# A change to a kernel

A Trainium2 kernel in Tile for eight cores. Each change is traced through the code before it is run; then its result is given, and at the end why.

## The inputs

From the reference program:

~~~python
D_MODEL = 1024
BATCH = 1
SEQ = 1024
DEPTH = 1
PLE_DIM = 256
HG_HEADS = 4
HG_DK = 128
HG_DV = 128
HG_KW = HG_HEADS * HG_DK
HG_VW = HG_HEADS * HG_DV
HG_CHUNK = 64
FOX_HEADS = 8
FOX_DH = 64
FOX_W = FOX_HEADS * FOX_DH
FOX_BLOCK = 128
D_FF = ((-(-8 * D_MODEL // 3) + 255) // 256) * 256
EPS = 1e-6
OFF_HG_Q = 0
OFF_HG_F = OFF_HG_Q + HG_KW
OFF_HG_I = OFF_HG_F + HG_KW
OFF_HG_G = OFF_HG_I + HG_VW
OFF_FOX_Q = OFF_HG_G + HG_VW
OFF_FOX_K = OFF_FOX_Q + FOX_W
OFF_FOX_V = OFF_FOX_K + FOX_W
OFF_FOX_F = OFF_FOX_V + FOX_W
OFF_GATE = OFF_FOX_F + FOX_HEADS
IN_COLS = OFF_GATE + 2 * D_MODEL
kernel_name = "hgrn2_fox_gated_hybrid"
_drawn_inputs = setup_float32
def setup_float32(seed: int = 0) -> dict:
    key = jax.random.key(0)
    ks = jax.random.split(key, 24)
    f32 = jnp.float32
    def w(k, shape, fan_in):
        return jax.random.normal(k, shape, f32) * (fan_in ** -0.5)
    def gain(k, shape):
        return 1.0 + 0.02 * jax.random.normal(k, shape, f32)
    return {
        "x": jax.random.normal(ks[0], (BATCH, SEQ, D_MODEL), f32),
        "p": jax.random.normal(ks[1], (DEPTH, BATCH, SEQ, PLE_DIM), f32),
        "norm_mix_g": gain(ks[2], (DEPTH, D_MODEL)),
        "w_in": w(ks[3], (DEPTH, D_MODEL, IN_COLS), D_MODEL),
        "hg_lb_logits": 0.1 * jax.random.normal(ks[4], (DEPTH + 1, HG_KW), f32),
        "hg_onorm_g": gain(ks[5], (DEPTH, HG_DV)),
        "fox_f_bias": jax.random.uniform(ks[6], (DEPTH, FOX_HEADS), f32, minval=1.0, maxval=4.0),
        "fox_q_norm_g": gain(ks[7], (DEPTH, FOX_DH)),
        "fox_k_norm_g": gain(ks[8], (DEPTH, FOX_DH)),
        "w_branch_a": w(ks[9], (DEPTH, HG_VW, D_MODEL), HG_VW),
        "w_branch_b": w(ks[10], (DEPTH, FOX_W, D_MODEL), FOX_W),
        "w_out": w(ks[11], (DEPTH, D_MODEL, D_MODEL), D_MODEL),
        "norm_ffn_g": gain(ks[12], (DEPTH, D_MODEL)),
        "w_ffn_gate": w(ks[13], (DEPTH, D_MODEL, D_FF), D_MODEL),
        "w_ffn_up": w(ks[14], (DEPTH, D_MODEL, D_FF), D_MODEL),
        "w_ffn_down": w(ks[15], (DEPTH, D_FF, D_MODEL), D_FF),
        "norm_ple_g": gain(ks[16], (DEPTH, D_MODEL)),
        "w_ple_gate": w(ks[17], (DEPTH, D_MODEL, D_MODEL), D_MODEL),
        "w_ple_proj": w(ks[18], (DEPTH, PLE_DIM, D_MODEL), PLE_DIM),
    }
def setup_float32(seed=0):
    import zlib
    import numpy as np
    out = dict(_drawn_inputs(seed))
    spreads = {}
    factors = {'norm_mix_g': 5.052,
     'hg_lb_logits': 8.0,
     'hg_onorm_g': 7.57,
     'fox_q_norm_g': 8.0,
     'fox_k_norm_g': 8.0,
     'norm_ffn_g': 14.751,
     'norm_ple_g': 200.0,
     'w_ple_gate': 22.848,
     'p': 8.0,
     'w_ple_proj': 8.0}
    for name, (base, spread) in spreads.items():
        noise = np.random.default_rng([zlib.crc32(name.encode()), seed]).standard_normal(out[name].shape)
        drawn = base * np.exp(spread * noise) if base else spread * noise
        out[name] = __import__('jax').numpy.asarray(drawn.astype(out[name].dtype))
    for name, factor in factors.items():
        out[name] = (out[name] * factor).astype(out[name].dtype)
    return out
def setup_inputs():
    return {k: jnp.asarray(v).astype(jnp.bfloat16) for k, v in setup_float32(0).items()}
~~~

## The kernel

This version passes the check below.

~~~python
import numpy as np
import ml_dtypes
import concourse.bass as bass
import concourse.tile as tile
from concourse import mybir
from concourse.replica_groups import PhysicalAddress, get_dma_mask_from_physical, logical_to_physical_core_id
BF = mybir.dt.bfloat16
FH = mybir.dt.float16
F32 = mybir.dt.float32
U8 = mybir.dt.uint8
AF = mybir.ActivationFunctionType
ALU = mybir.AluOpType
AX = mybir.AxisListType
EPS = 1e-6
def input_shard_spec():
    return {}
def _tables():
    i = np.arange(128)
    s, t = i[:, None], i[None, :]
    neg = -1e30
    idn = np.eye(128, dtype=np.float32)
    mask_n = np.where(t > s, neg, 0.0)
    mask_t = np.where(t < s, neg, 0.0)
    bfc = np.concatenate([idn, mask_n, mask_t], 1).astype(ml_dtypes.bfloat16)
    fhc = idn.astype(np.float16)
    tri = (s <= t).astype(np.float32)
    f32c = np.concatenate([tri, np.ones((128, 128), np.float32)], 1)
    m8 = (s // 16 == t // 16) & (s % 16 < 8) & (t % 16 >= 8)
    d8 = (s // 8 == t // 8) & (s <= t)
    u8c = np.concatenate([m8, d8], 1).astype(np.uint8)
    half = (np.arange(8) >= 4).astype(np.float32).reshape(1, 8)
    return bfc, fhc, f32c, u8c, half
def kernel(tc, ins, outs):
    nc = tc.nc
    V, S, P, T = nc.vector, nc.scalar, nc.gpsimd, nc.tensor
    pid = nc.partition_id()
    half = pid // 4
    oth = ((pid + 4) % 8) // 4
    head = pid % 4
    out = outs[0]
    D = bass.ds
    x = ins["x"][0]
    w_in = ins["w_in"][0]
    bfc_d, fhc_d, f32c_d, u8c_d, half_d = [nc.inline_tensor(a, name=n) for a, n in zip(_tables(), ["c_bf", "c_fh", "c_f32", "c_u8", "c_half"])]
    from contextlib import ExitStack
    st = ExitStack()
    with st:
        const = st.enter_context(tc.tile_pool(name="const", bufs=1))
        ring = st.enter_context(tc.tile_pool(name="ring", bufs=10))
        ps = st.enter_context(tc.tile_pool(name="ps", bufs=1, space=bass.MemoryType.PSUM))
        mix = ExitStack()
        mx = mix.enter_context(tc.tile_pool(name="mix", bufs=1, side="right"))
        early = ExitStack()
        ea = early.enter_context(tc.tile_pool(name="early", bufs=1))
        def psm():
            return ps.tile([128, 512], F32, name="m", tag="m", bufs=5)
        def pst(dt=FH):
            return ps.tile([128, 8, 128], dt, name="t", tag="t", bufs=2)
        bfc = const.tile([128, 384], BF, name="bfc")
        fhc = const.tile([128, 128], FH, name="fhc")
        f32c = const.tile([128, 256], F32, name="f32c")
        u8c = const.tile([128, 256], U8, name="u8c")
        halfc = const.tile([128, 1], F32, name="halfc")
        gainr = const.tile([26, 128], BF, name="gainr")
        gain = const.tile([128, 26], F32, name="gain")
        xo = const.tile([128, 1024], BF, name="xo")
        po = const.tile([128, 256], BF, name="po")
        fqg = const.tile([128, 64], BF, name="fqg")
        fkg = const.tile([128, 64], BF, name="fkg")
        gg = const.tile([128, 64], F32, name="gg")
        fb = const.tile([128, 1], BF, name="fb")
        ong = const.tile([128, 128], BF, name="ong")
        idb, idh = bfc[:, 0:128], fhc[:, :]
        nhalf = const.tile([128, 8], F32, name="nhalf")
        zc = const.tile([128, 1], F32, name="zc")
        V.memset(nhalf[:], -0.5)
        V.memset(zc[:], 0.0)
        epsc = const.tile([128, 1], F32, name="epsc")
        V.memset(epsc[:], EPS)
        wraw = ea.tile([128, 8, 706], BF, name="wraw")
        wv = w_in.rearrange("(k p) c -> p k c", p=128)
        V.memset(wraw[:, :, 321:322], 0.0)
        xs = [ea.tile([128, 1024], BF, name="xt", tag="xt", bufs=8) for _ in range(8)]
        def load_x(i):
            base = (half if i < 4 else oth) * 512 + (i % 4) * 128
            nc.sync.dma_start(out=xs[i][:], in_=x[D(base, 128), :])
        def load_w(eng, o, src, n):
            eng.dma_start(out=wraw[:, :, o : o + n], in_=wv[:, :, D(src, n)])
        sp = nc.sync
        S.dma_start(out=bfc[:], in_=bfc_d[:, :])
        load_x(0)
        S.dma_start(out=gainr[0:8, :], in_=ins["norm_mix_g"][0].rearrange("(k p) -> k p", p=128))
        S.dma_start(out=gainr[24:26, :], in_=ins["hg_lb_logits"][:, D(head * 128, 128)])
        load_w(sp, 0, 2048 + pid * 64, 64)
        load_w(sp, 64, 2560 + pid * 64, 64)
        load_w(sp, 128, 3072 + pid * 64, 64)
        load_x(1)
        load_w(sp, 192, 1024 + head * 128, 128)
        load_w(sp, 320, 3584 + pid, 1)
        sp.dma_start(out=fqg[:], in_=ins["fox_q_norm_g"][0:1, :].to_broadcast([128, 64]))
        sp.dma_start(out=fkg[:], in_=ins["fox_k_norm_g"][0:1, :].to_broadcast([128, 64]))
        sp.dma_start(out=fb[:], in_=ins["fox_f_bias"][0:1, D(pid, 1)].to_broadcast([128, 1]))
        load_x(2)
        load_w(sp, 322, 1536 + head * 128, 128)
        load_x(3)
        load_w(sp, 578, 512 + head * 128, 128)
        load_x(4)
        for n, k in enumerate(["norm_ffn_g", "norm_ple_g"]):
            sp.dma_start(out=gainr[8 * n + 8 : 8 * n + 16, :], in_=ins[k][0].rearrange("(k p) -> k p", p=128))
        load_w(sp, 450, head * 128, 128)
        load_x(5)
        load_x(6)
        load_x(7)
        sp.dma_start(out=ong[:], in_=ins["hg_onorm_g"][0:1, :].to_broadcast([128, 128]))
        pay_a = const.tile([128, 8, 128], FH, name="pay_a")
        pay_b = const.tile([128, 8, 64], FH, name="pay_b")
        rcv_a = const.tile([128, 8, 128], FH, name="rcv_a")
        rcv_b = const.tile([128, 8, 64], FH, name="rcv_b")
        sga = const.tile([128, 2048], FH, name="sga")
        pp = const.tile([128, 1024], FH, name="pp")
        hg = const.tile([128, 8, 128], FH, name="hg")
        def wtile(pieces, pool=None, after=None):
            t = (pool or ring).tile([128, 8, 512], BF, name="w", tag="w")
            if after is not None:
                P.tensor_copy(t[0:1, 0, 0:1], after)
            for dst, src in pieces(t):
                nc.sync.dma_start(out=dst, in_=src)
            return t
        kp = lambda ap: ap.rearrange("(k p) c -> p k c", p=128)
        def w_gu(n, pool=None, after=None):
            return wtile(lambda t: [(t[:, :, 0:256], kp(ins["w_ffn_gate"][0][:, n * 256 : n * 256 + 256])), (t[:, :, 256:512], kp(ins["w_ffn_up"][0][:, n * 256 : n * 256 + 256]))], pool, after)
        def w_dn(n, pool=None):
            m = 4 if n < 5 else 2
            return wtile(lambda t: [(t[:].rearrange("p (k a) c -> p k (a c)", a=2)[:, 0:m, :], kp(ins["w_ffn_down"][0][n * 512 : n * 512 + m * 128, :]))], pool)
        def w_gate(n):
            return wtile(lambda t: [(t[:], kp(w_in[:, 3592 + n * 512 : 4104 + n * 512]))])
        wgate = [w_gate(0), w_gate(1)]
        sp.dma_start(out=halfc[:], in_=half_d[0:1, D(pid, 1)].to_broadcast([128, 1]))
        sp.dma_start(out=f32c[:], in_=f32c_d[:, :])
        sp.dma_start(out=u8c[:], in_=u8c_d[:, :])
        sp.dma_start(out=po[:], in_=ins["p"][0][0][D(pid * 128, 128), :])
        wgate += [w_gate(2), w_gate(3)]
        wpp = wtile(lambda t: [(t[:].rearrange("p a b -> p (a b)")[:, 0:2048].rearrange("p (k c) -> p k c", k=2), kp(ins["w_ple_proj"][0]))])
        sp.dma_start(out=xo[:], in_=x[D(pid * 128, 128), :])
        wbr = [wtile(lambda t, n=n: [(t[:].rearrange("p (k a) c -> p k (a c)", a=2), kp(ins[n][0]))]) for n in ("w_branch_a", "w_branch_b")]
        wout = [wtile(lambda t, n=n: [(t[:], kp(ins["w_out"][0][:, n * 512 : n * 512 + 512]))]) for n in range(2)]
        wgu, wdn = {}, {}
        wgu[0] = w_gu(0)
        V.tensor_copy(fhc[:], bfc[:, 0:128])
        wsc = mx.tile([128, 8, 706], FH, name="wsc")
        def scale_w(a, b, ks=range(8), act=()):
            for k in ks:
                if k in act:
                    S.activation(wsc[:, k, a:b], wraw[:, k, a:b], AF.Copy, scale=gain[:, k : k + 1])
                else:
                    V.tensor_scalar(wsc[:, k, a:b], wraw[:, k, a:b], gain[:, k : k + 1], None, ALU.mult)
        hT = mx.tile([128, 8, 1024], FH, name="hT")
        qx = mx.tile([128, 8, 64], FH, name="qx")
        kx = mx.tile([128, 8, 64], FH, name="kx")
        vv = mx.tile([128, 8, 192], FH, name="vv")
        vf = mx.tile([128, 8, 65], FH, name="vf")
        gs = mx.tile([128, 4, 128], FH, name="gs")
        lgl = mx.tile([128, 8], F32, name="lgl")
        qT = mx.tile([67, 1024], FH, name="qT")
        kT = mx.tile([67, 1024], FH, name="kT")
        ss = mx.tile([128, 8], F32, name="ss")
        rs = mx.tile([128, 8], F32, name="rs")
        rq = mx.tile([128, 8, 2], F32, name="rq")
        def stat(i):
            S.activation(pp[:], xs[i][:], AF.Square, scale=1.0 / 32, accum_out=ss[:, i : i + 1])
            P.tensor_scalar(rs[:, i : i + 1], ss[:, i : i + 1], EPS, None, ALU.add)
            P.tensor_tensor(out=rs[:, i : i + 1], in0=rs[:, i : i + 1], in1=nhalf[:, 0:1], op=ALU.pow)
        def norm_x(i):
            xn = ea.tile([128, 1024], FH, name="xn", tag="xn", bufs=2)
            V.tensor_scalar(xn[:], xs[i][:], rs[:, i : i + 1], None, ALU.mult)
            return xn
        def norm_t(xn):
            tp = pst()
            for k in range(8):
                T.transpose(tp[:, k, :], xn[:, k * 128 : (k + 1) * 128], idh)
            return tp
        def norm_e(i, tp, evac):
            evac(hT[:, :, i * 128 : (i + 1) * 128], tp[:])
        def proj_mm(i, pa=None, a=0, b=321):
            pa = pa or psm()
            for k in range(8):
                T.matmul(pa[:, a:b], hT[:, k, i * 128 : (i + 1) * 128], wsc[:, k, a:b], start=(k == 0), stop=(k == 7))
            if a == 0:
                V.tensor_scalar(lgl[:, i : i + 1], pa[:, 320:321], fb[:], None, ALU.add)
            return pa
        def proj_sq(i, pa):
            for h in range(2):
                j2 = mx.tile([128, 64], FH, name="j2", tag="j2", bufs=2)
                S.activation(j2[:], pa[:, h * 64 : h * 64 + 64], AF.Square, scale=0.125, accum_out=rq[:, i, h : h + 1])
        def proj_rq(i):
            S.activation(rq[:, i, :], rq[:, i, :], AF.Ln, bias=epsc[:])
            S.activation(rq[:, i, :], rq[:, i, :], AF.Exp, scale=-0.5)
        def proj_v(i, pa):
            S.copy(vv[:, i, :], pa[:, 128:320])
        def proj_qk(i, pa):
            V.scalar_tensor_tensor(qx[:, i, :], pa[:, 0:64], rq[:, i, 0:1], gg[:], ALU.mult, ALU.mult)
            V.tensor_scalar(kx[:, i, :], pa[:, 64:128], rq[:, i, 1:2], None, ALU.mult)
        def proj_rq_pool(i):
            P.tensor_scalar(rq[:, i, :], rq[:, i, :], EPS, None, ALU.add)
            P.tensor_tensor(out=rq[:, i, :], in0=rq[:, i, :], in1=nhalf[:, 0:2], op=ALU.pow)
        def proj_gs_a(i, pa):
            S.activation(gs[:, i, :], pa[:, 322:450], AF.Sigmoid)
        def proj_gs_m(i, pa):
            V.tensor_tensor(out=gs[:, i, :], in0=gs[:, i, :], in1=pa[:, 322:450], op=ALU.mult)
        kx3 = mx.tile([128, 8, 3], FH, name="kx3")
        lg = mx.tile([128, 8], F32, name="lg")
        la = mx.tile([128, 8], F32, name="la")
        le = mx.tile([128, 8], F32, name="le")
        ncs = mx.tile([128, 8], F32, name="ncs")
        P.memset(kx3[:, :, 0:1], 1.0)
        P.memset(le[:, 0:1], 0.0)
        def c_in():
            V.tensor_copy(lg[:, D(half * 4, 4)], lgl[:, 0:4])
            V.tensor_copy(lg[:, D(oth * 4, 4)], lgl[:, 4:8])
            V.tensor_scalar(la[:], lg[:], -1.0, None, ALU.mult)
            V.tensor_tensor(out=la[:], in0=la[:], in1=lg[:], op=ALU.max)
            V.tensor_scalar(lg[:], lg[:], 0.0, None, ALU.min)
        def c_ls():
            S.activation(la[:], la[:], AF.Exp, scale=-1.0)
            S.activation(la[:], la[:], AF.Ln, bias=1.0)
            V.tensor_tensor(out=lg[:], in0=lg[:], in1=la[:], op=ALU.subtract)
            V.tensor_tensor_scan(le[:, 1:8], lg[:, 0:7], zc[:].to_broadcast([128, 7]), 0.0, ALU.add, ALU.add)
        def c_sum():
            pc = psm()
            T.matmul(pc[:, 0:8], f32c[:, 0:128], lg[:], start=True, stop=False)
            T.matmul(pc[:, 0:8], f32c[:, 128:256], le[:], start=False, stop=True)
            V.tensor_scalar(ncs[:], pc[:, 0:8], -1.0, None, ALU.mult)
            V.tensor_copy(kx3[:, :, 1], ncs[:])
            V.tensor_tensor(out=kx3[:, :, 2], in0=ncs[:], in1=kx3[:, :, 1], op=ALU.subtract)
        def fox_t(lh):
            o = half if lh == 0 else oth
            tp = pst()
            for i in range(4):
                T.transpose(tp[0:64, i, :], qx[:, lh * 4 + i, :], idh)
                T.transpose(tp[0:64, 4 + i, :], kx[:, lh * 4 + i, :], idh)
            V.tensor_copy(qT[0:64, D(o * 512, 512)].rearrange("p (i t) -> p i t", i=4), tp[0:64, 0:4, :])
            (S.copy if lh else V.tensor_copy)(kT[0:64, D(o * 512, 512)].rearrange("p (i t) -> p i t", i=4), tp[0:64, 4:8, :])
            P.tensor_copy(vf[:, D(o * 4, 4), 0:64], vv[:, lh * 4 : lh * 4 + 4, 0:64])
        lb = const.tile([128, 2], F32, name="lb")
        ldif = const.tile([128, 1], F32, name="ldif")
        noml = const.tile([128, 1], F32, name="noml")
        Bo = mx.tile([128, 513], F32, name="Bo")
        B2 = mx.tile([128, 513], F32, name="B2")
        ko = mx.tile([128, 512], FH, name="ko")
        ke = mx.tile([128, 512], FH, name="ke")
        sg = mx.tile([128, 512], F32, name="sg")
        sq = mx.tile([128, 512], FH, name="sq")
        qs = mx.tile([128, 512], FH, name="qs")
        qe = mx.tile([128, 512], FH, name="qe")
        qh = sq
        k2 = mx.tile([128, 512], FH, name="k2")
        dec = mx.tile([128, 4], F32, name="dec")
        kn = mx.tile([128, 4, 128], FH, name="kn")
        kn2 = mx.tile([128, 3, 128], FH, name="kn2")
        Ss = [mx.tile([128, 128], F32, name="S%d" % j) for j in range(3)]
        Sb = [mx.tile([128, 128], BF, name="Sb%d" % j) for j in range(4)]
        X = {w: mx.tile([128, 512], FH, name="X%d" % w) for w in (64, 32, 16, 8)}
        qd = mx.tile([128, 512], BF, name="qd")
        kd = mx.tile([128, 512], BF, name="kd")
        zt = mx.tile([128, 128], FH, name="zt")
        V.memset(zt[:], 0.0)
        V.memset(Bo[:, 0:1], 0.0)
        V.memset(vf[:, :, 64:65], 1.0)
        V.memset(qT[64:67, :], 1.0)
        V.memset(qT[64:65, :], 0.0)
        def dtile():
            return mx.tile([128, 512], F32, name="d", tag="d", bufs=5)
        def win(ap, w):
            return ap.rearrange("p (n w) -> p n w", w=w)
        Bt = Bo[:, 1:513]
        def diff(eng, w, first):
            d = dtile()
            eng.tensor_tensor(out=win(d[:], w), in0=win(Bt, w), in1=Bo[:, first:513:w].unsqueeze(2).to_broadcast([128, 512 // w, w]) if first else Bo[:, 0:512:w].unsqueeze(2).to_broadcast([128, 512 // w, w]), op=ALU.subtract)
            return d
        def H_in(a):
            pz = psm()
            for k in range(8):
                T.matmul(pz[:], wsc[:, k, a : a + 128], hT[:, k, 0:512], start=(k == 0), stop=(k == 7))
            return pz
        def H_scan():
            S.preload_act_table_set("natural_log_exp_and_others")
            S.activation(Bo[:, 1:513], sg[:], AF.Ln, scale=lb[:, 1:2], bias=lb[:, 0:1])
            V.tensor_tensor_scan(Bo[:, 1:513], Bo[:, 1:513], zc[:].to_broadcast([128, 512]), 0.0, ALU.add, ALU.add)
        def H_inter_q():
            d = diff(P, 128, 0)
            S.activation(qe[:], d[:], AF.Exp)
        def H_inter_k():
            d = diff(P, 128, 128)
            S.activation(k2[:, 0:384], d[:, 0:384], AF.Exp, scale=-1.0)
            P.tensor_tensor(out=k2[:, 0:384], in0=k2[:, 0:384], in1=ko[:, 0:384], op=ALU.mult)
        def H_kv_a():
            tp = pst()
            for j in range(3):
                T.transpose(tp[:, j, :], k2[:, j * 128 : (j + 1) * 128], idh)
            return tp
        def H_kv_a_ev(tp):
            S.copy(kn2[:], tp[:, 0:3, :])
        def H_kv_b():
            skv = psm()
            for j in range(3):
                T.matmul(skv[:, j * 128 : (j + 1) * 128], kn2[:, j, :], vv[:, j, 64:192], start=True, stop=True)
            V.tensor_copy(Ss[0][:], skv[:, 0:128])
            P.tensor_copy(Sb[1][:], Ss[0][:])
            for j in range(2):
                V.scalar_tensor_tensor(Ss[j + 1][:], Ss[j][:], dec[:, j + 1 : j + 2], skv[:, (j + 1) * 128 : (j + 2) * 128], ALU.mult, ALU.add)
                P.tensor_copy(Sb[j + 2][:], Ss[j + 1][:])
        def H_qh():
            S.activation(qh[:], Bt, AF.Exp)
            P.tensor_tensor(out=qh[:], in0=qh[:], in1=qs[:], op=ALU.mult)
        def H_level(w, eng, mul=V):
            H_level_exp(w, diff(eng, 2 * w, w), mul)
        def H_level_exp(w, d, mul):
            e3 = win(X[w][:], 2 * w)
            S.activation(e3[:, :, 0:w], win(d[:], 2 * w)[:, :, 0:w], AF.Exp, scale=-1.0)
            S.activation(e3[:, :, w : 2 * w], win(d[:], 2 * w)[:, :, w : 2 * w], AF.Exp)
            mul.tensor_tensor(out=e3[:, :, 0:w], in0=e3[:, :, 0:w], in1=win(ko[:], 2 * w)[:, :, 0:w], op=ALU.mult)
            mul.tensor_tensor(out=e3[:, :, w : 2 * w], in0=e3[:, :, w : 2 * w], in1=win(qs[:], 2 * w)[:, :, w : 2 * w], op=ALU.mult)
        def H_diag_exp(d):
            S.activation(qd[:], d[:], AF.Exp)
            S.activation(kd[:], d[:], AF.Exp, scale=-1.0)
            P.tensor_tensor(out=qd[:], in0=qd[:], in1=qs[:], op=ALU.mult)
            P.tensor_tensor(out=kd[:], in0=kd[:], in1=ko[:], op=ALU.mult)
        def gate_mm(n, k0, k1, pz=None):
            if pz is None:
                pz = ps.tile([128, 512], F32, name="g", tag="g", bufs=1)
            for k in range(k0, k1):
                T.matmul(pz[:], hg[:, k, :], wgate[n][:, k, :], start=(k == 0), stop=(k == 7))
            return pz
        def gate(n):
            pz = gate_mm(n, 0, 8)
            S.copy(sga[:, n * 512 : n * 512 + 512], pz[:])
        poT = const.tile([128, 2, 128], BF, name="poT")
        def p_proj_a():
            tp = pst(BF)
            for k in range(2):
                T.transpose(tp[:, k, :], po[:, k * 128 : k * 128 + 128], idb)
            S.copy(poT[:], tp[:, 0:2, :])
        def p_proj_b(n):
            wppv = wpp[:].rearrange("p a b -> p (a b)")
            pz = psm()
            for k in range(2):
                T.matmul(pz[:], poT[:, k, :], wppv[:, k * 1024 + n * 512 : k * 1024 + n * 512 + 512], start=(k == 0), stop=(k == 1))
            S.activation(pp[:, n * 512 : n * 512 + 512], pz[:], AF.Copy, scale=0.5)
        ET = mybir.EngineType
        order = tc.manual_schedule(engines={ET.PE, ET.DVE, ET.Activation})
        order.__enter__()
        S.preload_act_table_set("sigmoid_and_others")
        gps = pst(BF)
        T.transpose(gps[:, 0, 0:8], gainr[0:8, :], bfc[0:8, 0:8])
        V.tensor_copy(gain[:, 0:8], gps[:, 0, 0:8])
        stat(0)
        tp = norm_t(norm_x(0))
        scale_w(0, 192)
        norm_e(0, tp, V.tensor_copy)
        stat(1)
        scale_w(192, 322, act=range(4, 8))
        tp = norm_t(norm_x(1))
        norm_e(1, tp, S.copy)
        V.tensor_tensor(out=gg[:], in0=fqg[:], in1=fkg[:], op=ALU.mult)
        V.tensor_scalar(gg[:], gg[:], 0.125, None, ALU.mult)
        pa0 = proj_mm(0)
        stat(2)
        scale_w(322, 450)
        pa1 = proj_mm(1)
        proj_sq(0, pa0)
        proj_rq_pool(0)
        proj_v(0, pa0)
        proj_mm(0, pa0, 322, 450)
        proj_mm(1, pa1, 322, 450)
        tp = norm_t(norm_x(2))
        proj_sq(1, pa1)
        proj_rq_pool(1)
        stat(3)
        norm_e(2, tp, V.tensor_copy)
        proj_gs_a(0, pa0)
        proj_qk(0, pa0)
        proj_v(1, pa1)
        proj_gs_a(1, pa1)
        proj_gs_m(0, pa0)
        proj_qk(1, pa1)
        pa2 = proj_mm(2, b=450)
        xn3 = norm_x(3)
        proj_gs_m(1, pa1)
        proj_sq(2, pa2)
        proj_rq_pool(2)
        tp = norm_t(xn3)
        norm_e(3, tp, S.copy)
        proj_v(2, pa2)
        proj_gs_a(2, pa2)
        stat(4)
        scale_w(578, 706)
        proj_qk(2, pa2)
        proj_gs_m(2, pa2)
        pa3 = proj_mm(3, b=450)
        proj_sq(3, pa3)
        proj_rq_pool(3)
        xn4 = norm_x(4)
        proj_v(3, pa3)
        proj_gs_a(3, pa3)
        pzf = H_in(578)
        scale_w(450, 578)
        proj_qk(3, pa3)
        proj_gs_m(3, pa3)
        tp = norm_t(xn4)
        norm_e(4, tp, V.tensor_copy)
        gps = pst(BF)
        T.transpose(gps[:, 0, 0:26], gainr[:], bfc[0:26, 0:26])
        V.tensor_copy(gain[:, 8:26], gps[:, 0, 8:26])
        V.tensor_tensor(out=ldif[:], in0=gain[:, 24:25], in1=gain[:, 25:26], op=ALU.subtract)
        S.activation(lb[:, 0:1], ldif[:], AF.Sigmoid)
        S.activation(lb[:, 1:2], ldif[:], AF.Sigmoid, scale=-1.0)
        V.tensor_scalar(noml[:], lb[:, 1:2], -1.0, None, ALU.mult)
        S.activation(sg[:], pzf[:], AF.Sigmoid)
        stat(5)
        pzq = H_in(450)
        xn5 = norm_x(5)
        V.tensor_scalar(ko[:], sg[:], noml[:], lb[:, 1:2], ALU.mult, ALU.add)
        S.activation(sq[:], pzq[:], AF.Sigmoid)
        H_scan()
        V.tensor_tensor(out=qs[:], in0=sq[:], in1=pzq[:], op=ALU.mult)
        P.tensor_tensor(out=gs[:], in0=gs[:], in1=ong[:].unsqueeze(1).to_broadcast([128, 4, 128]), op=ALU.mult)
        fox_t(0)
        pa = proj_mm(4)
        tp = norm_t(xn5)
        norm_e(5, tp, V.tensor_copy)
        stat(6)
        proj_sq(4, pa)
        proj_rq(4)
        proj_v(4, pa)
        proj_qk(4, pa)
        V.tensor_tensor(out=hg[:], in0=hT[:, :, D(head * 128, 128)], in1=gain[:, 0:8].unsqueeze(2).to_broadcast([128, 8, 128]), op=ALU.mult)
        stat(7)
        tp = norm_t(norm_x(6))
        norm_e(6, tp, S.copy)
        gate(0)
        tp = norm_t(norm_x(7))
        norm_e(7, tp, V.tensor_copy)
        H_inter_q()
        pa = proj_mm(5)
        d32 = diff(V, 64, 32)
        proj_sq(5, pa)
        proj_rq(5)
        proj_v(5, pa)
        pa6 = proj_mm(6)
        proj_qk(5, pa)
        proj_sq(6, pa6)
        proj_rq(6)
        proj_v(6, pa6)
        V.tensor_tensor(out=qe[:], in0=qe[:], in1=qs[:], op=ALU.mult)
        proj_qk(6, pa6)
        H_inter_k()
        d64 = diff(P, 128, 64)
        pa = proj_mm(7)
        c_in()
        proj_sq(7, pa)
        c_ls()
        proj_rq(7)
        proj_v(7, pa)
        proj_qk(7, pa)
        V.tensor_tensor(out=dec[:], in0=Bo[:, 128:513:128], in1=Bo[:, 0:512:128], op=ALU.subtract)
        S.activation(dec[:], dec[:], AF.Exp)
        H_level_exp(64, d64, P)
        d16 = diff(P, 32, 16)
        early.close()
        ringb = st.enter_context(tc.tile_pool(name="ringb", bufs=3, reuse_waits="tile"))
        lt = mix.enter_context(tc.tile_pool(name="late", bufs=1, side="right", reuse_waits="tile"))
        wgu[1] = w_gu(1)
        wdn[0] = w_dn(0)
        wgu[2] = w_gu(2, ringb)
        wgu[3] = w_gu(3, ringb)
        wdn[1] = w_dn(1, ringb)
        sc = lt.tile([128, 512], FH, name="sc")
        def H_scores_a():
            pA = ps.tile([128, 512], F32, name="g", tag="g", bufs=1)
            T.matmul(pA[:], zt[:], qs[:], start=True, stop=False, skip_group_check=True)
            for j in range(4):
                for w in (64, 32, 16):
                    for i in range(64 // w):
                        a = 2 * w * i
                        kk = j * 128 + a
                        T.matmul(pA[a : a + w, kk + w : kk + 2 * w], X[w][:, kk : kk + w], X[w][:, kk + w : kk + 2 * w], start=False, stop=True, skip_group_check=True)
            S.copy(sc[:], pA[:])
        def H_scores_d(l, r):
            pX = psm()
            for j in range(4):
                c = slice(j * 128, (j + 1) * 128)
                T.matmul(pX[:, c], l[:, c], r[:, c], start=True, stop=True)
            return pX
        def H_merge(k, pX):
            v4 = lambda ap: ap.rearrange("p (j t) -> p j t", j=4)
            V.copy_predicated(v4(sc[:]), u8c[:, 128 * k : 128 * k + 128].unsqueeze(1).to_broadcast([128, 4, 128]), v4(pX[:]))
        ya = k2
        def H_out_mm():
            po_ = ps.tile([128, 512], F32, name="g", tag="g", bufs=1)
            for j in range(4):
                c = slice(j * 128, (j + 1) * 128)
                T.matmul(po_[:, c], sc[:, c], vv[:, j, 64:192], start=True, stop=False)
                if j:
                    T.matmul(po_[:, c], qe[:, c], Sb[j][:], start=False, stop=False)
                T.matmul(po_[:, c], qh[:, c], Sb[0][:], start=False, stop=True)
            return po_
        def H_out_sq(po_):
            sso = lt.tile([128, 4], F32, name="sso")
            for j in range(4):
                junk = lt.tile([128, 128], FH, name="junk", tag="junk", bufs=2)
                S.activation(junk[:, 0:128], po_[:, j * 128 : (j + 1) * 128], AF.Square, scale=128 ** -0.5, accum_out=sso[:, j : j + 1])
            S.activation(sso[:], sso[:], AF.Ln, bias=epsc[:])
            S.activation(sso[:], sso[:], AF.Exp, scale=-0.5)
            return sso
        def H_fin(po_, sso):
            tp = pst()
            for j in range(4):
                c = slice(j * 128, (j + 1) * 128)
                V.scalar_tensor_tensor(ya[:, c], po_[:, c], sso[:, j : j + 1], gs[:, j, :], ALU.mult, ALU.mult)
                T.transpose(tp[:, j, :], ya[:, j * 128 : (j + 1) * 128], idh)
            V.tensor_copy(pay_a[:, D(half * 4, 4), :], tp[:, 0:4, :])
        mm = lt.tile([128, 8, 2], F32, name="mm")
        nm = lt.tile([128, 8], FH, name="nm")
        def F_max(i, b):
            n = (i + 1) * 128
            c0, c1 = b * 512, min(n, b * 512 + 512)
            last = c1 == n
            sp_ = psm()
            T.matmul(sp_[:, 0 : c1 - c0], qT[:, i * 128 : n], kT[:, c0:c1], start=True, stop=not last)
            if last:
                T.matmul(sp_[:, c1 - c0 - 128 : c1 - c0], idb, bfc[:, 128:256], start=False, stop=True)
            V.reduce_max(mm[:, i, b : b + 1], sp_[:, 0 : c1 - c0], AX.X)
        def F_neg(h):
            s4 = slice(h * 4, h * 4 + 4)
            if h:
                V.tensor_tensor(out=mm[:, s4, 0], in0=mm[:, s4, 0], in1=mm[:, s4, 1], op=ALU.max)
            V.tensor_scalar(nm[:, s4], mm[:, s4, 0], -1.0, None, ALU.mult)
        def F_mrow(h):
            tp = pst()
            for i in range(4):
                T.transpose(tp[64:65, i, :], nm[:, h * 4 + i : h * 4 + i + 1], idh)
            V.tensor_copy(qT[64:65, h * 512 : h * 512 + 512].rearrange("p (i t) -> p i t", i=4), tp[64:65, 0:4, :])
        pT = [lt.tile([128, 1024 - 128 * j], FH, name="pT%d" % j) for j in range(8)]
        def F_exp(h, j):
            t0, t1 = max(j * 128, h * 512), h * 512 + 512
            sp_ = psm()
            dg = t0 == j * 128
            T.matmul(sp_[:, 0 : t1 - t0], kT[:, j * 128 : j * 128 + 128], qT[:, t0:t1], start=True, stop=not dg)
            if dg:
                T.matmul(sp_[:, 0:128], idb, bfc[:, 256:384], start=False, stop=True)
            S.activation(pT[j][:, t0 - j * 128 : t1 - j * 128], sp_[:, 0 : t1 - t0], AF.Exp)
        def F_pv(i):
            ov = psm()
            for j in range(i + 1):
                T.matmul(ov[:, 0:65], pT[j][:, (i - j) * 128 : (i - j + 1) * 128], vf[:, j, :], start=(j == 0), stop=(j == i))
            rd = lt.tile([128, 1], F32, name="rd", tag="rd", bufs=3)
            V.reciprocal(rd[:], ov[:, 64:65])
            V.tensor_scalar(pay_b[:, i, :], ov[:, 0:64], rd[:], None, ALU.mult)
        xch = tc.collective(replica_groups=[list(range(8))], shared_outs=[rcv_a[:], rcv_b[:]], sems=2)
        cc = xch.__enter__()
        P.memset(pay_a[:], 0.0)
        e2 = sg
        e2b = lt.tile([128, 512], FH, name="e2b")
        pf = psm()
        for k in range(8):
            T.matmul(pf[:], wsc[:, k, 578:706], hT[:, k, 512:1024], start=(k == 0), stop=(k == 7))
        S.activation(e2[:], pf[:], AF.Abs)
        c_sum()
        fox_t(1)
        tp = pst()
        for i in range(8):
            T.transpose(tp[64:67, i, :], kx3[:, i, :], idh)
        V.tensor_copy(kT[64:67, 0:512].rearrange("p (i t) -> p i t", i=4), tp[64:67, 0:4])
        S.copy(kT[64:67, 512:1024].rearrange("p (i t) -> p i t", i=4), tp[64:67, 4:8])
        S.activation(e2[:], e2[:], AF.Exp, scale=-1.0)
        dd = diff(P, 8, 4)
        d8 = diff(P, 16, 8)
        S.activation(e2[:], e2[:], AF.Ln, bias=1.0)
        for i in range(4):
            F_max(i, 0)
        H_kv_a_mm = H_kv_a()
        pz1 = gate_mm(1, 0, 2)
        H_kv_a_ev(H_kv_a_mm)
        H_level_exp(32, d32, P)
        H_level_exp(16, d16, P)
        F_neg(0)
        V.scalar_tensor_tensor(e2[:], pf[:], 0.0, e2[:], ALU.min, ALU.subtract)
        F_max(4, 0)
        gate_mm(1, 2, 4, pz1)
        F_mrow(0)
        F_max(4, 1)
        F_max(5, 0)
        gate_mm(1, 4, 8, pz1)
        S.activation(e2[:], e2[:], AF.Exp)
        S.activation(B2[:, 0:512], e2[:], AF.Ln, scale=lb[:, 1:2], bias=lb[:, 0:1])
        S.copy(sga[:, 512:1024], pz1[:])
        V.tensor_scalar(dd[:], dd[:], 80.0, -80.0, ALU.min, ALU.max)
        H_level_exp(8, d8, P)
        P.tensor_scalar(ke[:], e2[:], noml[:], lb[:, 1:2], ALU.mult, ALU.add)
        V.tensor_tensor_scan(B2[:, 0:512], B2[:, 0:512], zc[:].to_broadcast([128, 512]), 0.0, ALU.add, ALU.add)
        F_max(5, 1)
        pz2 = ps.tile([128, 512], F32, name="t2", tag="t", bufs=2)
        gate_mm(2, 0, 3, pz2)
        F_max(6, 0)
        H_diag_exp(dd)
        gate_mm(2, 3, 5, pz2)
        F_max(6, 1)
        H_scores_a()
        S.activation(e2b[:], B2[:, 0:512], AF.Exp, scale=-1.0, bias=B2[:, 511:512])
        P.tensor_tensor(out=ke[:], in0=ke[:], in1=e2b[:], op=ALU.mult)
        F_max(7, 0)
        gate_mm(2, 5, 8, pz2)
        F_max(7, 1)
        S.copy(sga[:, 1024:1536], pz2[:])
        for j in range(4):
            F_exp(0, j)
        S.activation(qh[:], Bt, AF.Exp)
        P.tensor_tensor(out=qh[:], in0=qh[:], in1=qs[:], op=ALU.mult)
        F_neg(1)
        F_mrow(1)
        pB = H_scores_d(X[8], X[8])
        pC = H_scores_d(kd, qd)
        H_merge(0, pB)
        H_merge(1, pC)
        F_exp(1, 0)
        F_exp(1, 1)
        tp = pst()
        for j in range(4):
            T.transpose(tp[:, j, :], ke[:, j * 128 : (j + 1) * 128], idh)
        V.tensor_copy(kn[:], tp[:, 0:4, :])
        F_exp(1, 2)
        F_exp(1, 3)
        sp = psm()
        for j in range(4):
            T.matmul(sp[:, 0:128], kn[:, j, :], vv[:, 4 + j, 64:192], start=(j == 0), stop=(j == 3))
        V.tensor_scalar(Sb[0][:], sp[:, 0:128], halfc[:], None, ALU.mult)
        H_kv_b()
        for j in range(4, 8):
            F_exp(1, j)
        po_ = H_out_mm()
        sso = H_out_sq(po_)
        for i in range(4):
            F_pv(i)
        H_fin(po_, sso)
        cc.remote_dma_broadcast_einops(rcv_a[:], pay_a[:], remote_sem=cc.sems[0], rearrange="R p S f -> S p R f")
        for i in range(4, 8):
            F_pv(i)
        cc.remote_dma_broadcast_einops(rcv_b[:], pay_b[:], remote_sem=cc.sems[1], rearrange="R p S f -> S p R f")
        p_proj_a()
        pz3 = gate_mm(3, 0, 8, psm())
        tc.keep_in_program_order(S.preload_act_table_set("silu_and_others"))
        S.activation(sga[:, 0:1536], sga[:, 0:1536], AF.Tanh, scale=0.5)
        S.activation(sga[:, 1536:2048], pz3[:], AF.Tanh, scale=0.5)
        cc.wait_inc(cc.sems[0], 16, acquire=[rcv_a[:]])
        cc.wait_inc(cc.sems[1], 16, acquire=[rcv_b[:]])
        xch.__exit__(None, None, None)
        mix.close()
        dn = st.enter_context(tc.tile_pool(name="dense", bufs=1, side="right", reuse_waits="tile"))
        ring2 = st.enter_context(tc.tile_pool(name="ring2", bufs=4, side="right", reuse_waits="tile"))
        wgu[4] = w_gu(4, None, rcv_b[0:1, 0, 0:1])
        wgu[5] = w_gu(5)
        wdn[2] = w_dn(2)
        wgu[6] = w_gu(6, ring2)
        wgu[7] = w_gu(7, ring2)
        wdn[3] = w_dn(3, ring2)
        wgu[8] = w_gu(8, ring2)
        wgu[9] = w_gu(9)
        wdn[4] = w_dn(4)
        wgu[10] = w_gu(10)
        wdn[5] = w_dn(5)
        wple = [wtile(lambda t, n=n: [(t[:], kp(ins["w_ple_gate"][0][:, n * 512 : n * 512 + 512]))]) for n in range(2)]
        yT = dn.tile([128, 8, 128], FH, name="yT")
        def get_a():
            V.tensor_copy(yT[:, 0:4, :], rcv_a[:, D(half * 4, 4), :])
        def get_b():
            tp = pst()
            for a in range(4):
                T.transpose(tp[:, a, :], rcv_b[:, 2 * a : 2 * a + 2, :].rearrange("p h d -> p (h d)"), idh)
            S.copy(yT[:, 4:8, :], tp[:, 0:4, :])
        mg = dn.tile([128, 1024], FH, name="mg")
        mt = [dn.tile([128, 512], FH, name="mt%d" % n) for n in range(4)]
        def branch(b, n):
            wb = wbr[b][:].rearrange("p (k a) c -> p k (a c)", a=2)
            pu = psm()
            for k in range(4):
                T.matmul(pu[:], yT[:, 4 * b + k, :], wb[:, k, n * 512 : n * 512 + 512], start=(k == 0), stop=(k == 3))
            return pu
        def gated(b, n, pu):
            o = b * 1024 + n * 512
            V.scalar_tensor_tensor(mt[2 * b + n][:], sga[:, o : o + 512], 1.0, pu[:], ALU.add, ALU.mult)
        get_a()
        pua = [branch(0, 0), branch(0, 1)]
        get_b()
        p_proj_b(0)
        p_proj_b(1)
        for n in range(2):
            gated(0, n, pua[n])
        pub = [branch(1, 0), branch(1, 1)]
        for n in range(2):
            gated(1, n, pub[n])
            V.tensor_tensor(out=mg[:, n * 512 : n * 512 + 512], in0=mt[n][:], in1=mt[2 + n][:], op=ALU.add)
        mgT = dn.tile([128, 8, 128], FH, name="mgT")
        def flip(src, hh):
            tp = pst()
            for k in range(4):
                T.transpose(tp[:, k, :], src[:, (hh * 4 + k) * 128 : (hh * 4 + k + 1) * 128], idh)
            return tp
        pz1 = [psm(), psm()]
        def w_out_mm(kh, n):
            for k in range(kh * 4, kh * 4 + 4):
                T.matmul(pz1[n][:], mgT[:, k, :], wout[n][:, k, :], start=(k == 0), stop=(k == 7))
        tp = flip(mg, 0)
        S.copy(mgT[:, 0:4, :], tp[:, 0:4, :])
        w_out_mm(0, 0)
        tp = flip(mg, 1)
        V.tensor_copy(mgT[:, 4:8, :], tp[:, 0:4, :])
        w_out_mm(0, 1)
        x1 = dn.tile([128, 1024], FH, name="x1")
        hfT = dn.tile([128, 8, 128], BF, name="hfT")
        for n in range(2):
            c = slice(n * 512, n * 512 + 512)
            w_out_mm(1, n)
            V.scalar_tensor_tensor(x1[:, c], pz1[n][:], 0.5, xo[:, c], ALU.mult, ALU.add)
        tp = flip(x1, 0)
        for k in range(4):
            S.activation(hfT[:, k, :], tp[:, k, :], AF.Copy, scale=gain[:, 8 + k : 9 + k])
        order.__exit__(None, None, None)
        tp = flip(x1, 1)
        V.tensor_tensor(out=hfT[:, 4:8, :], in0=tp[:, 0:4, :], in1=gain[:, 12:16].unsqueeze(2).to_broadcast([128, 4, 128]), op=ALU.mult)
        def rstd_of(xf, name, f=1.0, parts=2):
            s_ = dn.tile([128, 2], F32, name=name)
            r_ = dn.tile([128, 1], F32, name=name + "r")
            j_ = dn.tile([128, 1024], FH, name="junk2", tag="junk2", bufs=1)
            w = 1024 // parts
            for n in range(parts):
                S.activation(j_[:, n * w : n * w + w], xf[:, n * w : n * w + w], AF.Square, scale=f / 32, accum_out=s_[:, n : n + 1])
            if parts == 2:
                P.tensor_scalar(r_[:], s_[:, 0:1], s_[:, 1:2], EPS * f * f, ALU.add, ALU.add)
            else:
                P.tensor_scalar(r_[:], s_[:, 0:1], EPS * f * f, None, ALU.add)
            P.tensor_tensor(out=r_[:], in0=r_[:], in1=nhalf[:, 0:1], op=ALU.pow)
            return r_
        r1 = rstd_of(x1, "r1", parts=1)
        hid = dn.tile([128, 2816], BF, name="hid")
        hidT = dn.tile([128, 22, 128], BF, name="hidT")
        pd = [psm(), psm()]
        def down(m, cols=(0, 1)):
            wv_ = wdn[m][:].rearrange("p (k a) c -> p k (a c)", a=2)
            for k in range(m * 4, min(22, m * 4 + 4)):
                for n in cols:
                    T.matmul(pd[n][:], hidT[:, k, :], wv_[:, k % 4, n * 512 : n * 512 + 512], start=(k == 0), stop=(k == 21))
        def hid_t(n):
            tp = pst(BF)
            for q in range(2):
                T.transpose(tp[:, q, :], hid[:, n * 256 + q * 128 : n * 256 + q * 128 + 128], idb)
            V.tensor_copy(hidT[:, 2 * n : 2 * n + 2, :], tp[:, 0:2, :])
        for n in range(11):
            pz = psm()
            for k in range(8):
                T.matmul(pz[:], hfT[:, k, :], wgu[n][:, k, :], start=(k == 0), stop=(k == 7))
            sl = dn.tile([128, 256], F32, name="sl", tag="sl", bufs=3)
            S.activation(sl[:], pz[:, 0:256], AF.Silu, scale=r1[:])
            V.scalar_tensor_tensor(hid[:, n * 256 : n * 256 + 256], pz[:, 256:512], r1[:], sl[:], ALU.mult, ALU.mult)
            if n:
                hid_t(n - 1)
            if n in (3, 5, 7):
                down((n - 3) // 2)
            if n in (8, 9):
                for m in range(8 * (n - 8), 8 * (n - 8) + 8):
                    wt, k = wple[m // 8], m % 8
                    V.tensor_scalar(wt[:].bitcast(FH)[:, k, :], wt[:, k, :], gain[:, 16 + k : 17 + k], None, ALU.mult)
        hid_t(10)
        x2 = dn.tile([128, 1024], FH, name="x2")
        hpT = dn.tile([128, 8, 128], FH, name="hpT")
        def x2_half(n):
            c = slice(n * 512, n * 512 + 512)
            V.tensor_tensor(out=x2[:, c], in0=pd[n][:], in1=x1[:, c], op=ALU.add)
        def hp_half(n, ev):
            tp = pst()
            for k in range(4):
                T.transpose(tp[:, k, :], x2[:, (n * 4 + k) * 128 : (n * 4 + k + 1) * 128], idh)
            ev(hpT[:, 4 * n : 4 * n + 4, :], tp[:, 0:4, :])
        pq = {}
        def ple_mm(n, k0, k1):
            if k0 == 0:
                pq[n] = psm()
            for k in range(k0, k1):
                T.matmul(pq[n][:, 0:256], hpT[:, k, :], wple[n // 2][:].bitcast(FH)[:, k, (n % 2) * 256 : (n % 2) * 256 + 256], start=(k == 0), stop=(k == 7))
        order = tc.manual_schedule(engines={ET.PE, ET.DVE, ET.Activation})
        order.__enter__()
        down(3, (0,))
        down(4, (0,))
        down(5, (0,))
        x2_half(0)
        down(3, (1,))
        s2 = dn.tile([128, 2], F32, name="s2")
        r2 = dn.tile([128, 1], F32, name="r2")
        j2_ = dn.tile([128, 1024], FH, name="junk3")
        def sq2(n):
            c = slice(n * 512, n * 512 + 512)
            S.activation(j2_[:, c], x2[:, c], AF.Square, scale=1.0 / 16, accum_out=s2[:, n : n + 1])
        sq2(0)
        down(4, (1,))
        hp_half(0, S.copy)
        down(5, (1,))
        x2_half(1)
        sq2(1)
        P.tensor_scalar(r2[:], s2[:, 0:1], s2[:, 1:2], EPS * 4, ALU.add, ALU.add)
        P.tensor_tensor(out=r2[:], in0=r2[:], in1=nhalf[:, 0:1], op=ALU.pow)
        ple_mm(0, 0, 4)
        hp_half(1, V.tensor_copy)
        ple_mm(1, 0, 4)
        def eight(mask):
            out_mask = 0
            while out_mask.bit_count() < 8:
                out_mask |= mask & -mask
                mask &= mask - 1
            return out_mask
        oo = dn.tile([128, 1024], BF, name="oo")
        og = [ring.tile([128, 8, 512], BF, name="w", tag="w") for n in range(2)]
        ogq = [og[n // 2][:, :, (n % 2) * 256 : (n % 2) * 256 + 256] for n in range(4)]
        with tc.collective(replica_groups=[list(range(8))], shared_outs=[og[0][:], og[1][:]], sems=4) as cc:
            for n in range(4):
                c = slice(n * 256, n * 256 + 256)
                ple_mm(n, 4 if n < 2 else 0, 8)
                pz = pq[n]
                sl = dn.tile([128, 256], FH, name="sl2", tag="sl2", bufs=4)
                S.activation(sl[:], pz[:, 0:256], AF.Tanh, scale=r2[:])
                V.scalar_tensor_tensor(sl[:], sl[:], 1.0, pp[:, c], ALU.add, ALU.mult)
                V.tensor_tensor(out=oo[:, c], in0=sl[:], in1=x2[:, c], op=ALU.add)
            order.__exit__(None, None, None)
            for arm in tc.SwitchCoreId([mybir.EngineType.Pool]):
                rank = arm.logical % 8
                to = PhysicalAddress.from_phys(logical_to_physical_core_id(arm.logical - rank, arm.node_id_4), node_id=arm.node_id_4)
                mask = eight(get_dma_mask_from_physical(arm.pa.phys, to.phys))
                if rank == 0:
                    cc.wait_entry_barrier(synchronizes=[])
                for n in range(4):
                    if rank:
                        cc.remote_dma(ogq[n][:, rank, :], oo[:, n * 256 : n * 256 + 256], remote_sem=cc.sems[n], pid=to.pnc, routing_id=to.rid, dma_engine_mask=mask)
                    else:
                        cc.wait_inc(cc.sems[n], 56, acquire=[ogq[n]])
        ov = out[0].rearrange("(r p) f -> p r f", p=128)
        with tc.If(pid == 0):
            for n in range(4):
                eng = nc.sync if n % 2 == 0 else S
                c = slice(n * 256, n * 256 + 256)
                if n % 2:
                    c2 = slice(n * 256 - 256, n * 256 + 256)
                    eng.dma_start(out=ov[:, 0, c2], in_=oo[:, c2])
                eng.dma_start(out=ov[:, 1:8, c], in_=ogq[n][:, 1:8, :])
~~~

## The check

Each version is built for the chip and then run in the instruction-level simulator with its race detector on. The run must end, and the outputs must be finite and agree with the reference within bounds. A version can fail by a data race, a semaphore race, a deadlock, NaN or inf, wrong values, a read of memory that it has not written, or a refusal by the build. The simulator fills memory that was never written with NaN and refuses most reads of bytes that still belong to an earlier tile. Tile gives a tile its slot at its first write; tiles of one tag take their slots in the order in which the code first writes them, while other ready work may be reordered; a deadlock over slots is found when the kernel is built.

## Change 1, to the kernel above

~~~diff
--- before.py
+++ after.py
@@ -171,7 +171,7 @@
             P.tensor_scalar(rs[:, i : i + 1], ss[:, i : i + 1], EPS, None, ALU.add)
             P.tensor_tensor(out=rs[:, i : i + 1], in0=rs[:, i : i + 1], in1=nhalf[:, 0:1], op=ALU.pow)
         def norm_x(i):
-            xn = ea.tile([128, 1024], FH, name="xn", tag="xn", bufs=2)
+            xn = ea.tile([128, 1024], FH, name="xn", tag="xn", bufs=3)
             V.tensor_scalar(xn[:], xs[i][:], rs[:, i : i + 1], None, ALU.mult)
             return xn
         def norm_t(xn):
@@ -185,8 +185,6 @@
             pa = pa or psm()
             for k in range(8):
                 T.matmul(pa[:, a:b], hT[:, k, i * 128 : (i + 1) * 128], wsc[:, k, a:b], start=(k == 0), stop=(k == 7))
-            if a == 0:
-                V.tensor_scalar(lgl[:, i : i + 1], pa[:, 320:321], fb[:], None, ALU.add)
             return pa
         def proj_sq(i, pa):
             for h in range(2):
@@ -197,7 +195,11 @@
             S.activation(rq[:, i, :], rq[:, i, :], AF.Exp, scale=-0.5)
         def proj_v(i, pa):
             S.copy(vv[:, i, :], pa[:, 128:320])
+        def proj_lgl(i, pa):
+            V.tensor_scalar(lgl[:, i : i + 1], pa[:, 320:321], fb[:], None, ALU.add)
         def proj_qk(i, pa):
+            if i < 7:
+                proj_lgl(i, pa)
             V.scalar_tensor_tensor(qx[:, i, :], pa[:, 0:64], rq[:, i, 0:1], gg[:], ALU.mult, ALU.mult)
             V.tensor_scalar(kx[:, i, :], pa[:, 64:128], rq[:, i, 1:2], None, ALU.mult)
         def proj_rq_pool(i):
@@ -347,7 +349,7 @@
                 T.matmul(pz[:], poT[:, k, :], wppv[:, k * 1024 + n * 512 : k * 1024 + n * 512 + 512], start=(k == 0), stop=(k == 1))
             S.activation(pp[:, n * 512 : n * 512 + 512], pz[:], AF.Copy, scale=0.5)
         ET = mybir.EngineType
-        order = tc.manual_schedule(engines={ET.PE, ET.DVE, ET.Activation})
+        order = tc.manual_schedule(engines={ET.PE, ET.DVE, ET.Activation, ET.Pool})
         order.__enter__()
         S.preload_act_table_set("sigmoid_and_others")
         gps = pst(BF)
@@ -360,54 +362,58 @@
         stat(1)
         scale_w(192, 322, act=range(4, 8))
         tp = norm_t(norm_x(1))
-        norm_e(1, tp, S.copy)
+        norm_e(1, tp, V.tensor_copy)
         V.tensor_tensor(out=gg[:], in0=fqg[:], in1=fkg[:], op=ALU.mult)
         V.tensor_scalar(gg[:], gg[:], 0.125, None, ALU.mult)
         pa0 = proj_mm(0)
         stat(2)
         scale_w(322, 450)
+        xn2 = norm_x(2)
         pa1 = proj_mm(1)
         proj_sq(0, pa0)
         proj_rq_pool(0)
         proj_v(0, pa0)
+        tp = norm_t(xn2)
         proj_mm(0, pa0, 322, 450)
         proj_mm(1, pa1, 322, 450)
-        tp = norm_t(norm_x(2))
+        stat(3)
+        norm_e(2, tp, V.tensor_copy)
+        proj_qk(0, pa0)
         proj_sq(1, pa1)
         proj_rq_pool(1)
-        stat(3)
-        norm_e(2, tp, V.tensor_copy)
+        proj_v(1, pa1)
         proj_gs_a(0, pa0)
-        proj_qk(0, pa0)
-        proj_v(1, pa1)
         proj_gs_a(1, pa1)
+        pa2 = proj_mm(2, b=450)
+        xn3 = norm_x(3)
         proj_gs_m(0, pa0)
         proj_qk(1, pa1)
-        pa2 = proj_mm(2, b=450)
-        xn3 = norm_x(3)
         proj_gs_m(1, pa1)
+        tp = norm_t(xn3)
+        norm_e(3, tp, S.copy)
+        scale_w(578, 706, act=range(4, 8))
         proj_sq(2, pa2)
         proj_rq_pool(2)
-        tp = norm_t(xn3)
-        norm_e(3, tp, S.copy)
         proj_v(2, pa2)
         proj_gs_a(2, pa2)
         stat(4)
-        scale_w(578, 706)
+        pa3 = proj_mm(3, b=450)
         proj_qk(2, pa2)
         proj_gs_m(2, pa2)
-        pa3 = proj_mm(3, b=450)
+        xn4 = norm_x(4)
+        tp = norm_t(xn4)
+        norm_e(4, tp, V.tensor_copy)
+        stat(5)
+        pzf = H_in(578)
+        scale_w(450, 578)
         proj_sq(3, pa3)
         proj_rq_pool(3)
-        xn4 = norm_x(4)
         proj_v(3, pa3)
         proj_gs_a(3, pa3)
-        pzf = H_in(578)
-        scale_w(450, 578)
+        stat(6)
         proj_qk(3, pa3)
         proj_gs_m(3, pa3)
-        tp = norm_t(xn4)
-        norm_e(4, tp, V.tensor_copy)
+        xn5 = norm_x(5)
         gps = pst(BF)
         T.transpose(gps[:, 0, 0:26], gainr[:], bfc[0:26, 0:26])
         V.tensor_copy(gain[:, 8:26], gps[:, 0, 8:26])
@@ -416,30 +422,29 @@
         S.activation(lb[:, 1:2], ldif[:], AF.Sigmoid, scale=-1.0)
         V.tensor_scalar(noml[:], lb[:, 1:2], -1.0, None, ALU.mult)
         S.activation(sg[:], pzf[:], AF.Sigmoid)
-        stat(5)
+        tp = norm_t(xn5)
+        norm_e(5, tp, S.copy)
         pzq = H_in(450)
-        xn5 = norm_x(5)
+        xn6 = norm_x(6)
+        stat(7)
         V.tensor_scalar(ko[:], sg[:], noml[:], lb[:, 1:2], ALU.mult, ALU.add)
+        P.tensor_tensor(out=gs[:], in0=gs[:], in1=ong[:].unsqueeze(1).to_broadcast([128, 4, 128]), op=ALU.mult)
+        fox_t(0)
         S.activation(sq[:], pzq[:], AF.Sigmoid)
+        pa = proj_mm(4)
         H_scan()
         V.tensor_tensor(out=qs[:], in0=sq[:], in1=pzq[:], op=ALU.mult)
-        P.tensor_tensor(out=gs[:], in0=gs[:], in1=ong[:].unsqueeze(1).to_broadcast([128, 4, 128]), op=ALU.mult)
-        fox_t(0)
-        pa = proj_mm(4)
-        tp = norm_t(xn5)
-        norm_e(5, tp, V.tensor_copy)
-        stat(6)
+        tp = norm_t(xn6)
+        norm_e(6, tp, V.tensor_copy)
+        V.tensor_tensor(out=hg[:], in0=hT[:, :, D(head * 128, 128)], in1=gain[:, 0:8].unsqueeze(2).to_broadcast([128, 8, 128]), op=ALU.mult)
+        xn7 = norm_x(7)
         proj_sq(4, pa)
         proj_rq(4)
         proj_v(4, pa)
         proj_qk(4, pa)
-        V.tensor_tensor(out=hg[:], in0=hT[:, :, D(head * 128, 128)], in1=gain[:, 0:8].unsqueeze(2).to_broadcast([128, 8, 128]), op=ALU.mult)
-        stat(7)
-        tp = norm_t(norm_x(6))
-        norm_e(6, tp, S.copy)
+        tp = norm_t(xn7)
+        norm_e(7, tp, V.tensor_copy)
         gate(0)
-        tp = norm_t(norm_x(7))
-        norm_e(7, tp, V.tensor_copy)
         H_inter_q()
         pa = proj_mm(5)
         d32 = diff(V, 64, 32)
@@ -456,6 +461,7 @@
         H_inter_k()
         d64 = diff(P, 128, 64)
         pa = proj_mm(7)
+        proj_lgl(7, pa)
         c_in()
         proj_sq(7, pa)
         c_ls()
~~~

### Trace

1. The diff, in order.
 - `xn` goes from `bufs=2` to `bufs=3`: 2048 more bytes per partition in pool `early`.
 - The `lgl` write leaves `proj_mm` for a new `proj_lgl`, called by `proj_qk` when `i < 7`, and by hand for 7.
 - `ET.Pool` joins the first `manual_schedule`.
 - The stat / norm / projection sequence is reordered. It touches PSUM tags "m" (5), "t" (2) and "g" (1), plus `xn`, `hT`, `wsc`, `rq`, `gs` and `hg`. Evacuations 1, 5 and 6 change engine, and `scale_w(578, 706)` puts k=4..7 on the scalar engine.
 - `proj_lgl(7, pa)` is added before `c_in()`.

2. Does the third `xn` fit? Sizes per partition, small tiles rounded to 32 bytes.
 - const 21120; ring 10 × 8192 = 81920.
 - early: `wraw` 11296 + `xt` 16384 + `xn` 6144 = 33824.
 - mix: `wsc` 11296, `hT` 16384, `d` 10240, the rest 35040, in all 72960.
 - Together 209824. The Trainium skill's SBUF page gives about 208 KiB usable, so about 3,000 remain.
 - After `early.close()`: 21120 + 81920 + ringb 24576 + mix 72960 + late about 12000 = 212576. This is unchanged by the diff and larger than the new peak. The space holds.

3. The new `xn` slot ends near byte 136864, inside what `late` later covers on the right. Could a late tile be written while an `xn` is read? The last `xn` reader is `norm_t(xn7)`, before `early.close()`, and `late` is opened with `reuse_waits="tile"`, so its writes wait for those releases.

4. Who writes `lgl` before `c_in` reads columns 0:8? `proj_qk(0)` to `proj_qk(6)` all stand above `pa = proj_mm(7)`, and `proj_lgl(7, pa)` stands between that and `c_in()`. `proj_qk(7)` comes later and skips it. Each column is written once, before the read.

5. `proj_lgl(0, pa0)` now reads column 320 after `proj_mm(0, pa0, 322, 450)`, whose `start=True` falls in the same bank. Is column 320 lost? The Trainium skill's PSUM page says such a start clears bits over the bank, not data, and bytes not written stay readable. No later matmul accumulates into 0:321. The value survives.

6. Can in-order engines deadlock over tag "t" (2 slots)? Sequence:
 - gps; tp0 (out by `norm_e(0)`); tp1, evacuated at once.
 - tp2, taken after tp0 and tp1 are evacuated, and emptied by `norm_e(2)` before tp3.
 - tp3 then `norm_e(3)`; tp4 then `norm_e(4)`; gps with its copy; tp5 then `norm_e(5)`.
 - `fox_t(0)`; tp6 then `norm_e(6)`; tp7 then `norm_e(7)`.
 
 At most two are live, and every release stands earlier in program order than the allocation needing it.

7. Tag "m" (5 slots): pa0, pa1, pa2, pa3, pzf fill all five, if nothing is free.
 - pzq is sixth; pa0 ended at `proj_gs_m(0, pa0)`, above.
 - pa(4) needs one slot; pa1 ended at `proj_gs_m(1, pa1)`.
 - proj_mm(5), (6), (7) come after the ends of pa2, pa3 and pzf (`sg` sigmoid).
 - pf follows the `qs` multiply, the last read of pzq.
 
 All waits point backward. Tag "g": `gate(0)` ends with its own `S.copy` before `H_scores_a`.

8. `xn` (3 slots): xn2 is written while xn0 and xn1 have their transposes above it; from then on each `norm_t` precedes the third following `norm_x`. No forward wait.

9. Are sources ready where order moved?
 - norm_x(2) after `stat(2)`, xn3 after `stat(3)`, xn4 after `stat(4)`, xn5 after `stat(5)`, xn6 after `stat(6)`, xn7 after `stat(7)`.
 - `H_in(578)` needs `hT` 0:512 (`norm_e(3)` above) and `wsc` 578:706 (scaled above). `H_in(450)` follows `scale_w(450, 578)`.
 - proj_mm(4) follows `norm_e(4)`; proj_mm(5) follows `norm_e(5)`.
 - `hg` reads block `head` of the first four, all written.
 - `proj_qk(0..3)` each follow their `proj_rq_pool`.
 - `fox_t(0)` follows `proj_qk(3)` and `proj_v(3)`.
 
 `pa` is not rebound between `proj_mm(4)` and `proj_qk(4)`; `tp` inside `fox_t` is local.

10. Activation tables: `proj_gs_a(3)`, both `lb` sigmoids, `sg` and `sq` all precede `H_scan()`, which preloads the log/exp set. After it come Ln, Exp, Square and Copy, as the function bodies call them. The moved `stat(5..7)` use Square only.

11. Operands: scalar Copy with `scale=gain[:, k : k + 1]` from bf16 SBUF to fp16 SBUF is legal, and gain 0:8 is filled by the first gps copy. Moving the evacuations between vector and scalar reads PSUM, which both may do. No new Pool instruction touches PSUM.

12. Pool in program order: does some Pool instruction block one needed earlier?
 - The `gs` multiply waits for the `ong` DMA, issued on the sync queue with no Pool dependence.
 - `H_inter_q` and `H_inter_k` diffs need `Bo` from `H_scan`, above.
 - "d" (5 slots): d32, d64, d16, dd and d8 are held at most together; the inter tiles and d64 are released by exps above dd, leaving d32, d16, dd and d8, four.
 - `P.tensor_copy(Sb...)` reads `Ss` computed just above.

13. The exchange is on Pool too. `P.memset(pay_a)` precedes `H_fin`. The two broadcasts precede both `wait_inc(…, 16)`, so no core sits in a wait before sending its own data. The copy in `w_gu(4, None, rcv_b…)` follows the waits; its ring slot comes from `wgate[2]`, finished in `gate_mm(2, 5, 8, pz2)`. No cycle between cores appears. How the builder places the entry signals is not printed.

14. Weighing: no fault was found. The riskiest new accesses are the late `lgl` reads, closed by `proj_lgl(7, pa)` above `c_in()`. The riskiest ordering is Pool under the manual schedule, closed by the backward slot releases and by both sends preceding the waits. The forecast is a pass, with a little doubt left for Pool scheduling around the collective.

Verdict before the run: it passes the check (chance of passing: 87 in 100).

### Result

The version passed the check.

## Why change 1 passed

A near version read memory that it had not written, or went out of bounds:

~~~text
concourse.bass_interp.WorkerFailure: Worker process crashed during simulation: 1 (exit code 1), 2 (exit code 1), 3 (exit code 1), 4 (exit code 1), 5 (exit code 1), 6 (exit code 1), 7 (exit code 1), 8 (exit code 1)
Worker 1 raised RuntimeError: Attempt to read data for sbuf tensor lgl_212 (id: 56) accessed memory that's partially uninitialized
(The other workers' errors are in this exception's `raised`, and on stderr.)
~~~

From that version to this one:

~~~diff
--- before.py
+++ after.py
@@ -196,6 +196,9 @@
         def proj_v(i, pa):
             S.copy(vv[:, i, :], pa[:, 128:320])
+        def proj_lgl(i, pa):
+            V.tensor_scalar(lgl[:, i : i + 1], pa[:, 320:321], fb[:], None, ALU.add)
         def proj_qk(i, pa):
-            V.tensor_scalar(lgl[:, i : i + 1], pa[:, 320:321], fb[:], None, ALU.add)
+            if i < 7:
+                proj_lgl(i, pa)
             V.scalar_tensor_tensor(qx[:, i, :], pa[:, 0:64], rq[:, i, 0:1], gg[:], ALU.mult, ALU.mult)
             V.tensor_scalar(kx[:, i, :], pa[:, 64:128], rq[:, i, 1:2], None, ALU.mult)
@@ -459,4 +462,5 @@
         d64 = diff(P, 128, 64)
         pa = proj_mm(7)
+        proj_lgl(7, pa)
         c_in()
         proj_sq(7, pa)
~~~

The weak place was the eighth column of `lgl`. `c_in()` copies `lgl[:, 0:4]` and `lgl[:, 4:8]`, so all eight columns must be written before it in program order. The change takes the write out of `proj_mm` and puts it under `proj_qk`. For blocks 0 to 6, `proj_qk(i, pa)` stands above `c_in()`. For block 7 it stands below, after `proj_rq(7)` and `proj_v(7, pa)`. The added `proj_lgl(7, pa)`, directly after `pa = proj_mm(7)`, writes column 7 in time, and `if i < 7` keeps `proj_qk(7, pa)` from writing it again.

The near version lacked exactly these lines: `proj_qk` wrote every column, so column 7 came after the read. Its message names `lgl_212` as "partially uninitialized", which fits seven columns written and one not.

The deciding rule comes from the code and the check: the bytes of a tile that a vector instruction reads must be written by an earlier instruction in the order the code writes them. Reading column 320 after the second projection group is also sound. The PSUM skill page says `first_mm` clears bits over the bank and leaves unwritten data in place.

The trace in hindsight. The forecast was right, and step 4 decided it by placing each `lgl` write against `c_in()`. Step 5 closed the bank question.

Step 6 stands: `norm_e(1, tp, V.tensor_copy)` follows the tp1 transposes at once, so every release is above the allocation that needs it. Step 12's count stands too: `H_level_exp(64, d64, P)` releases d64 above dd, and d32, d16, dd and d8 are live until their later exps.

Step 10's list of functions after `H_scan()` is incomplete: the unchanged `AF.Abs` on `e2` comes before the next preload, and Tanh follows that preload. Step 13's reason, "no core sits in a wait before sending its own data", rests on a wrong picture: `cc.wait_inc` as called here executes nothing and holds no engine, and this core's later reads and writes of `rcv_a` and `rcv_b` wait for the counts. The conclusions of both steps stand.

Step 2's late total, "about 12000", is borne out: the printed late tiles, small ones rounded to 32 bytes, sum to 12000. Step 13 leaves the entry signals to unprinted builder code. The pass settles the doubt about Pool order in the simulator; a chip run is not run.

To carry over. When a write is moved from one helper into another, find every call of the new helper and check that each index is written above the first reader; here the last block's call stood below `c_in()`.
